# A change to a kernel

A Trainium2 kernel in Tile for eight cores. Each change is traced through the code before it is run; then its result is given, and at the end why.

## The inputs

From the reference program:

~~~python
D_MODEL = 2048
BATCH = 1
SEQ = 256
DEPTH = 1
PLE_DIM = 256
SC_WIDTH = D_MODEL // 2
SC_KERNEL = 3
CF_WIDTH = D_MODEL // 2
CF_KERNEL = 31
GLA_HEADS = 4
GLA_KEY_DIM = D_MODEL // 2
GLA_VAL_DIM = D_MODEL
GLA_DK = GLA_KEY_DIM // GLA_HEADS
GLA_DV = GLA_VAL_DIM // GLA_HEADS
GLA_GATE_RANK = 16
GLA_GATE_NORMALIZER = 16.0
GLA_CHUNK = 64
D_FF = -(-8 * D_MODEL // (3 * 256)) * 256
EPS = 1e-6
IN_SPLITS = (SC_WIDTH, SC_WIDTH, SC_WIDTH,
             CF_WIDTH, CF_WIDTH,
             GLA_KEY_DIM, GLA_KEY_DIM, GLA_VAL_DIM,
             GLA_VAL_DIM, GLA_GATE_RANK,
             D_MODEL, D_MODEL, D_MODEL)
IN_COLS = sum(IN_SPLITS)
kernel_name = "hybrid_conv_conformer_gla_trunk"
_drawn_inputs = setup_float32
def setup_float32(seed: int = 0) -> dict:
    key = jax.random.key(0)
    ks = jax.random.split(key, 24)
    nrm = lambda k, shape, scale: jax.random.normal(k, shape, jnp.float32) * scale
    gain = lambda k, shape: 1.0 + 0.05 * jax.random.normal(k, shape, jnp.float32)
    L = DEPTH
    return {
        "x": nrm(ks[0], (BATCH, SEQ, D_MODEL), 1.0),
        "p": nrm(ks[1], (DEPTH, BATCH, SEQ, PLE_DIM), 1.0),
        "g_mix": gain(ks[2], (L, D_MODEL)),
        "w_in": nrm(ks[3], (L, D_MODEL, IN_COLS), D_MODEL ** -0.5),
        "sc_conv_w": nrm(ks[4], (L, SC_KERNEL, SC_WIDTH), SC_KERNEL ** -0.5),
        "sc_conv_b": nrm(ks[5], (L, SC_WIDTH), 0.01),
        "w_sc_out": nrm(ks[6], (L, SC_WIDTH, D_MODEL), SC_WIDTH ** -0.5),
        "cf_conv_w": nrm(ks[7], (L, CF_KERNEL, CF_WIDTH), CF_KERNEL ** -0.5),
        "cf_conv_b": nrm(ks[8], (L, CF_WIDTH), 0.01),
        "cf_ln_g": gain(ks[9], (L, CF_WIDTH)),
        "cf_ln_b": nrm(ks[10], (L, CF_WIDTH), 0.01),
        "w_cf_out": nrm(ks[11], (L, CF_WIDTH, D_MODEL), CF_WIDTH ** -0.5),
        "w_gla_gk": nrm(ks[12], (L, GLA_GATE_RANK, GLA_KEY_DIM), GLA_GATE_RANK ** -0.5),
        "b_gla_gk": nrm(ks[13], (L, GLA_KEY_DIM), 0.01),
        "g_gla_norm": gain(ks[14], (L, GLA_DV)),
        "w_gla_out": nrm(ks[15], (L, GLA_VAL_DIM, D_MODEL), GLA_VAL_DIM ** -0.5),
        "w_o": nrm(ks[16], (L, D_MODEL, D_MODEL), D_MODEL ** -0.5),
        "g_ffn": gain(ks[17], (L, D_MODEL)),
        "w_gate_up": nrm(ks[18], (L, D_MODEL, 2 * D_FF), D_MODEL ** -0.5),
        "w_down": nrm(ks[19], (L, D_FF, D_MODEL), D_FF ** -0.5),
        "g_ple": gain(ks[20], (L, D_MODEL)),
        "w_ple_gate": nrm(ks[21], (L, D_MODEL, D_MODEL), D_MODEL ** -0.5),
        "w_ple": nrm(ks[22], (L, PLE_DIM, D_MODEL), PLE_DIM ** -0.5),
        "g_final": gain(ks[23], (D_MODEL,)),
    }
def setup_float32(seed=0):
    import zlib
    import numpy as np
    out = dict(_drawn_inputs(seed))
    spreads = {}
    factors = {'sc_conv_b': 21.535,
     'cf_conv_b': 8.0,
     'cf_ln_g': 3.468,
     'cf_ln_b': 33.236,
     'b_gla_gk': 8.0,
     'g_gla_norm': 4.379,
     'g_ple': 30.682,
     'g_ffn': 3.052}
    for name, (base, spread) in spreads.items():
        noise = np.random.default_rng([zlib.crc32(name.encode()), seed]).standard_normal(out[name].shape)
        drawn = base * np.exp(spread * noise) if base else spread * noise
        out[name] = __import__('jax').numpy.asarray(drawn.astype(out[name].dtype))
    for name, factor in factors.items():
        out[name] = (out[name] * factor).astype(out[name].dtype)
    return out
def setup_inputs():
    return {k: jnp.asarray(v).astype(jnp.bfloat16) for k, v in setup_float32(0).items()}
~~~

## The kernel

This version passes the check below. Parts that the changes do not touch are left out, as marked.

~~~python
import numpy as np
import concourse.bass as bass
from concourse import mybir
G8 = [list(range(8))]
BF = mybir.dt.bfloat16
F32 = mybir.dt.float32
ACT = mybir.ActivationFunctionType
ALU = mybir.AluOpType
AX = mybir.AxisListType
CORES = ("core_a", "core_b", "hbm")
PAIRS = ("core_a", "core_b")
D = 2048
T = 256
P = 128
KT = D // P
EPS = 1e-6
O_SCB, O_SCC, O_SCX, O_CFA, O_CFG = 0, 1024, 2048, 3072, 4096
O_Q, O_K, O_V, O_G, O_LR = 5120, 6144, 7168, 9216, 11264
O_MA, O_MB, O_MC = 11280, 13328, 15376
SUB = 32
RD = float(D) ** -0.5
NB = T // SUB
# ... lines 23 to 44 left out
ET = mybir.EngineType
ORDER = {ET.PE, ET.DVE, ET.Activation, ET.SP}
def kernel(tc, ins, outs):
    nc = tc.nc
    out = outs[0]
    V, S, PE, GP = nc.vector, nc.scalar, nc.tensor, nc.gpsimd
# ... lines 51 to 54 left out
    with ExitStack() as st:
# ... lines 56 to 59 left out
        pt = st.enter_context(tc.psum_pool(name="pt", bufs=2))
        est = ExitStack()
        ep = est.enter_context(tc.sbuf_pool(name="early", bufs=1))
        tpool = [est.enter_context(tc.sbuf_pool(name="tmpe", bufs=8))]
        nbuf = [4, 2]
        class _TP:
            def tile(self, shape, dt, name, bufs=None):
                n_ = int(np.prod(shape[1:])) * (4 if dt == F32 else 2)
                if bufs == 1:
                    return ep.tile(shape, dt, name=name)
                tag, nb = ("f16", 8) if n_ <= 16 else ("f512", nbuf[0]) if n_ <= 512 else ("f1k", nbuf[1])
                return tpool[0].tile(shape, dt, name=name, tag=tag, bufs=nb)
        tp = _TP()
        def win_slice(off, width, k0=0, k1=KT):
            return w_in[0, k0 * P:k1 * P, bass.ds(off, width)].rearrange("(k p) c -> p k c", p=P)
        def wload(dst, src):
            nc.sync.dma_start(out=dst, in_=src)
# ... lines 77 to 80 left out
        identb = cst.tile([P, P], BF, name="identb")
        rows1 = cst.tile([KT, P], BF, name="rows1")
        wgk = cst.tile([17, 256], BF, name="wgk")
        mask0 = cst.tile([P, 2 * P], BF, name="mask0")
        ident32 = cst.tile([P, P], F32, name="ident32")
        ones32 = cst.tile([P, P], F32, name="ones32")
        xe = ap_.tile([P, 4 * D], BF, name="xe")
# ... lines 88 to 97 left out
        onesb = cst.tile([P, P], BF, name="onesb")
        V.memset(onesb[:], 1.0)
        NBK = 4
        SB = T // NBK
        KW = NBK * T
        mhalf = cst.tile([P, 4], F32, name="mhalf")
        V.memset(mhalf[:], -0.5)
        Kp = ep.tile([P, 2, KW + T], BF, name="Kp")
        V.memset(Kp[:], 0.0)
        rows = cst.tile([64, P], BF, name="rows")
        R_ = {}
# ... lines 109 to 119 left out
        NR = n
        BIG = 12288
        def big(nm):
            return wp.tile([P, BIG], BF, name=nm, tag="big", bufs=5)
        def part(t, off, k, w):
            return t[:, off:off + k * w].rearrange("p (k c) -> p k c", c=w)
        bg0, bg1, bg2, bg3 = big("bg0"), big("bg1"), big("bg2"), big("bg3")
        wlr = cst.tile([P, KT, 16], BF, name="wlr")
# ... lines 128 to 133 left out
        def load_win(dst, off):
            for k0 in (0, 8):
                wload(dst[:, k0:k0 + 8, :], win_slice(off, dst.shape[2], k0, k0 + 8))
# ... lines 137 to 140 left out
        x_own = ep.tile([P, 2, 256], BF, name="x_own")
        p_sb = cst.tile([P, 2, 256], BF, name="p_sb")
        gfin = cst.tile([P, 256], BF, name="gfin")
        w_ple = cst.tile([P, 2, 256], BF, name="w_ple")
        def load_k16(t, src):
            for k0 in (0, 8):
                wload(t[:, k0:k0 + 8, :], src[0, k0 * P:(k0 + 8) * P, :].rearrange("(k p) c -> p k c", p=P))
        def gate(dst, src):
            V.tensor_copy(dst, src)
        bg4 = big("bg4")
        wo, wpg = part(bg4, 0, KT, 256), part(bg4, 4096, KT, 256)
        HV = [(0, P), (P, T)]
        def vc(nm, i=0):
            return vec[:, R_[nm] + i:R_[nm] + i + 1]
        def rsqrt(dst, ms):
            return GP.tensor_tensor(dst, ms, mhalf[:, 0:ms.shape[1]], ALU.pow)
        def allgather(dst, src, pat, stream):
            with tc.collective(replica_groups=G8, shared_outs=[dst], sems=1, stream=stream) as cc:
                inc = cc.remote_dma_broadcast_einops(dst, src, remote_sem=cc.sems[0], repeat=pat)
                cc.wait_inc(cc.sems[0], inc, acquire=[dst])
        ms_ctx = tc.manual_schedule(engines=ORDER)
        ms_ctx.__enter__()
        wps = pt.tile([P, P], F32, name="wps", tag="s0", bufs=1)
        for _ in range(56):
            PE.matmul(wps[:], lhsT=onesb[:], rhs=onesb[:], start=True, stop=True)
        gmix = cst.tile([P, KT], F32, name="gmix")
        hT = ep.tile([P, KT, T], BF, name="hT")
        ss = cst.tile([P, 2, 5], F32, name="ss")
        V.memset(ss[:, :, 4:5], EPS)
        r0 = cst.tile([P, 2], F32, name="r0")
        dgr = ep.tile([P, 2, P], BF, name="dgr")
        CK = 31
        gbuf = ap_.tile([P, 2, 2112], BF, name="gbuf")
        gflat = gbuf[:].rearrange("p a b -> p (a b)")
        dgw = gflat[:, 0:CK * P].rearrange("p (k c) -> p k c", c=P)
        rsm = tp.tile([P, 2], F32, name="rsm", bufs=1)
        HD = D // 2
        gm_ps = pt.tile([P, KT], BF, name="gm_ps", tag="t")
        PE.transpose(gm_ps[:], rows1[:], identb[:KT, :KT])
        def sq(h, q_):
            o = q_ * HD
            V.scalar_tensor_tensor(gflat[:, 0:HD // 2], x_sb[:, h, o:o + HD // 2], 1.0 / D, x_sb[:, h, o:o + HD // 2],
                                   ALU.mult, ALU.mult, accum_out=ss[:, h, q_ * 2:q_ * 2 + 1])
            S.activation(gflat[:, HD:HD + HD // 2], x_sb[:, h, o + HD // 2:o + HD], ACT.Square, scale=RD,
                         accum_out=ss[:, h, q_ * 2 + 1:q_ * 2 + 2])
        def rsum(h):
            V.tensor_reduce(rsm[:, h:h + 1], ss[:, h, :], AX.X, ALU.add)
            return rsqrt(r0[:, h:h + 1], rsm[:, h:h + 1])
        def diag(h):
            V.tensor_scalar(dgr[:, h, :], identb[:], r0[:, h:h + 1], None, ALU.mult)
        def trg(h, k0):
            tr = ps.tile([P, 4, P], F32, name="tr", tag="m")
            for j in range(4):
                PE.matmul(tr[:, j, :], lhsT=x_sb[:, h, (k0 + j) * P:(k0 + j + 1) * P], rhs=dgr[:, h, :],
                          start=True, stop=True)
            return tr
        def trv(h, k0, tr):
            if k0 % 8 == 0 or (h == 1 and k0 == 12):
                V.tensor_tensor(hT[:, k0:k0 + 4, h * P:(h + 1) * P], tr[:],
                                gmix[:, k0:k0 + 4].unsqueeze(2).to_broadcast([P, 4, P]), ALU.mult)
            else:
                for j in range(4):
                    S.activation(hT[:, k0 + j, h * P:(h + 1) * P], tr[:, j, :], ACT.Copy,
                                 scale=gmix[:, k0 + j:k0 + j + 1])
# ... lines 205 to 207 left out
        rsum(0)
        sq(1, 0)
        diag(0)
        trs = [trg(0, k0) for k0 in range(0, KT, 4)]
        sq(1, 1)
        pw_i = rsum(1)
        trv(0, 0, trs[0])
# ... lines 215 to 219 left out
        v_ps = pt.tile([P, 64], BF, name="v_ps", tag="t")
        PE.transpose(v_ps[:, :NR], rows[:NR, :], identb[:NR, :NR])
        vec = cst.tile([P, 64], F32, name="vec")
# ... lines 223 to 225 left out
        with tc.issue_after(getattr(pw_i, "ins", pw_i)):
            nc.gpsimd.dma_start(out=mask0[:], in_=ctab[:])
        def colmm(dst, w, c0):
            for k in range(KT):
                PE.matmul(dst, lhsT=w[:, k, c0:c0 + P], rhs=hT[:, k, :], start=(k == 0), stop=(k == KT - 1))
        def colmm2(w):
            z = ps.tile([P, 2, T], F32, name="zp", tag="m")
            for t_ in range(2):
                colmm(z[:, t_, :], w, t_ * P)
            return z
        V.tensor_copy(ident32[:], identb[:])
        lrT = cst.tile([17, T], BF, name="lrT")
        V.memset(lrT[:], 1.0)
        lp = ps.tile([16, T], F32, name="lp", tag="m")
        qkp = ps.tile([P, T], F32, name="qkp", tag="m")
        for a, b in HV:
            for k in range(KT):
                PE.matmul(lp[:, a:b], lhsT=wlr[:, k, :], rhs=hT[:, k, a:b], start=(k == 0), stop=(k == KT - 1))
            for k in range(KT):
                PE.matmul(qkp[:, a:b], lhsT=wqk[:, k, 0:P], rhs=hT[:, k, a:b], start=(k == 0), stop=(k == KT - 1))
        S.copy(lrT[0:16, :], lp[:])
        qkq = ps.tile([P, T], F32, name="qkq", tag="m")
        gp = pt.tile([P, 2, T], F32, name="gp", tag="t")
# ... lines 249 to 253 left out
        qkm = ep.tile([P, 2 * T], BF, name="qkm")
        S.copy(qkm[:, 0:T], qkp[:])
        S.copy(qkm[:, T:2 * T], qkq[:])
        rq = xe[:, 4096:8192].rearrange("p (r f) -> p r f", r=8)
        allgather(rq, qkm[:], "R p f -> S p R f", "qk")
        kz = ep.tile([P, 2, T], BF, name="kz")
# ... lines 260 to 264 left out
        load_win(wma, pid * 256 + O_MA)
        F2 = [P, 2, T]
        ab = ep.tile(F2, F32, name="ab")
        mn = ep.tile(F2, F32, name="mn")
        V.tensor_scalar(mn[:], gp[:], 0.0, None, ALU.min)
        V.scalar_tensor_tensor(ab[:], mn[:], 2.0, gp[:], ALU.mult, ALU.subtract)
        S.preload_act_table_set("natural_log_exp_and_others")
        S.activation(ab[:], ab[:], ACT.Exp)
        S.activation(ab[:], ab[:], ACT.Ln, bias=1.0)
        S.preload_act_table_set("exp_and_others")
        V.tensor_tensor(mn[:], mn[:], ab[:], ALU.subtract)
        zer = ep.tile([P, T], F32, name="zer")
        GP.memset(zer[:], 0.0)
        bcum = ep.tile(F2, F32, name="bcum")
        for t_ in range(2):
            V.tensor_tensor_scan(bcum[:, t_, :], mn[:, t_, :], zer[:], 0.0, ALU.add, ALU.add)
        b4 = bcum[:].rearrange("p t (b s) -> p (t b) s", s=SB)
        ctr = b4[:, :, SB // 2 - 1:SB // 2]
        dd = ep.tile([P, 2 * NBK, SB], F32, name="dd")
        V.tensor_tensor(dd[:], b4, ctr.to_broadcast([P, 2 * NBK, SB]), ALU.subtract)
        V.tensor_scalar(dd[:], dd[:], 960.0, -960.0, ALU.min, ALU.max)
        bc16 = cst.tile([P, 2 * NBK], F32, name="bc16")
        V.tensor_scalar(bc16[:], ctr.rearrange("p a o -> p (a o)"), 1.0 / 16, None, ALU.mult)
        for c0 in range(0, CK, 4):
            c1 = min(CK, c0 + 4)
            GP.tensor_tensor(dgw[:, c0:c1, :], identb[:].unsqueeze(1).to_broadcast([P, c1 - c0, P]),
                             vec[:, R_["cf_w"] + c0:R_["cf_w"] + c1].unsqueeze(2).to_broadcast([P, c1 - c0, P]), ALU.mult)
        vb = ep.tile([P, 2, 256], BF, name="vb")
        vp = ps.tile([P, 2, 256], F32, name="vp", tag="m")
        for h in range(2):
            for k in range(KT):
                PE.matmul(vp[:, h, :], lhsT=hT[:, k, h * P:(h + 1) * P], rhs=wv[:, k, :], start=(k == 0), stop=(k == KT - 1))
        S.copy(vb[:], vp[:])
        cgp = ps.tile([P, T], F32, name="cgp", tag="m")
        colmm(cgp[:], wcg, 0)
        csig = zer
        S.activation(csig[:], cgp[:], ACT.Tanh, scale=0.5)
        u_pad = ep.tile([P, CK - 1 + T], BF, name="u_pad")
        V.memset(u_pad[:, 0:CK - 1], 0.0)
        en = ep.tile([P, 2, NBK, SB], BF, name="en")
        S.activation(en[:].rearrange("p t b s -> p (t b s)"), dd[:].rearrange("p b s -> p (b s)"), ACT.Exp, scale=-1.0 / 16)
        eq = ep.tile(F2, BF, name="eq")
        S.activation(eq[:].rearrange("p t s -> p (t s)"), dd[:].rearrange("p b s -> p (b s)"), ACT.Exp, scale=1.0 / 16)
        V.tensor_copy(kz[:].rearrange("p t s -> p (t s)").unsqueeze(1), rq[:, bass.ds(head * 2 + 1, 1), :])
        Qp = ep.tile(F2, BF, name="Qp")
# ... lines 310 to 313 left out
        eb = ep.tile([P, 2, NBK, T], BF, name="eb")
        for B in range(1, NBK):
            w_ = B * SB
            for t_ in range(2):
                S.activation(eb[:, t_, B, :w_], bcum[:, t_, :w_], ACT.Exp, scale=-1.0 / 16,
                             bias=bc16[:, t_ * NBK + B:t_ * NBK + B + 1])
            V.tensor_tensor(Kp[:, :, B * T:B * T + w_], kz[:, :, :w_], eb[:, :, B, :w_], ALU.mult)
        V.tensor_scalar(csig[:], csig[:], 0.5, 0.5, ALU.mult, ALU.add)
        cap = ps.tile([P, T], F32, name="cap", tag="m")
        colmm(cap[:], wca, 0)
        V.tensor_tensor(u_pad[:, CK - 1:], cap[:], csig[:], ALU.mult)
        P0 = ep.tile([P, T], BF, name="P0")
        P1 = ep.tile([P, P], BF, name="P1")
        s0 = pt.tile([P, T], F32, name="s0", tag="s0", bufs=1)
        s1 = pt.tile([P, P], F32, name="s1", tag="s1", bufs=1)
# ... lines 329 to 332 left out
        HB = NBK // 2
        for B in range(HB, NBK):
            for t_ in range(2):
                PE.matmul(s1[:, (B - HB) * SB:(B - HB + 1) * SB], lhsT=Kp[:, t_, B * T + P:B * T + 2 * P],
                          rhs=Qp[:, t_, B * SB:(B + 1) * SB], start=(t_ == 0), stop=(t_ == 1))
        V.scalar_tensor_tensor(P0[:], s0[:], 1e30, mask0[:], ALU.min, ALU.mult)
        V.scalar_tensor_tensor(P1[:], s1[:], 1e30, mask0[:, 0:P], ALU.min, ALU.mult)
        sccp = ps.tile([P, T], F32, name="sccp", tag="m")
        colmm(sccp[:], wscc, 0)
        scc = tp.tile([P, T], F32, name="scc", bufs=1)
        S.copy(scc[:], sccp[:])
        oT = mn
        st6 = cst.tile([P, 6], F32, name="st6")
        sqo = ep.tile(F2, BF, name="sqo")
        op_ = ps.tile(F2, F32, name="op_", tag="m")
        for e in range(2):
            PE.matmul(op_[:, e, :], lhsT=vb[:, 0, e * P:(e + 1) * P], rhs=P0[:], start=True, stop=False)
            PE.matmul(op_[:, e, P:T], lhsT=vb[:, 1, e * P:(e + 1) * P], rhs=P1[:], start=False, stop=True)
        V.tensor_copy(oT[:], op_[:])
        S.activation(sqo[:].rearrange("p e t -> p (e t)"), op_[:].rearrange("p e t -> p (e t)"), ACT.Square)
        cv = ps.tile([P, T], F32, name="cv", tag="m")
        for j in range(CK):
            PE.matmul(cv[:], lhsT=dgw[:, j, :], rhs=u_pad[:, j:j + T], start=(j == 0), stop=(j == CK - 1))
        sp = pt.tile([P, 6], F32, name="sp", tag="t")
        for h in range(2):
            for e in range(2):
                PE.matmul(sp[:, 4 + h:5 + h], lhsT=sqo[:, e, h * P:(h + 1) * P], rhs=onesb[:, 0:1], start=(e == 0), stop=(e == 1))
        cacc = ep.tile([P, T], F32, name="cacc")
        cb = ep.tile(F2, BF, name="cb")
        V.tensor_scalar(cb[:, 0, :], cv[:], vc("cf_b"), None, ALU.add)
        S.activation(cb[:, 1, :], cv[:], ACT.Square, bias=vc("cf_b"))
        V.tensor_scalar(cacc[:], cv[:], vc("cf_b"), None, ALU.add)
        scxp = ps.tile([P, T], F32, name="scxp", tag="m")
        for k in range(KT):
            PE.matmul(scxp[:], lhsT=wscx[:, k, :], rhs=hT[:, k, :], start=(k == 0), stop=(k == KT - 1))
            if k == 7:
                for h in range(2):
                    for q_ in range(2):
                        PE.matmul(sp[:, q_ * 2 + h:q_ * 2 + h + 1], lhsT=cb[:, q_, h * P:(h + 1) * P], rhs=onesb[:, 0:1], start=True, stop=True)
                V.tensor_copy(st6[:], sp[:])
        stg = ap_.tile([P, 8, 6], F32, name="stg")
        allgather(stg[:], st6[:], "R p f -> S p R f", "st")
# ... lines 375 to 381 left out
        s_pad = ep.tile([P, 2 + T], F32, name="s_pad")
        V.memset(s_pad[:, 0:2], 0.0)
        V.tensor_tensor(s_pad[:, 2:], scc[:], scxp[:], ALU.mult)
        sacc = tp.tile([P, T], F32, name="sacc", bufs=1)
        V.tensor_scalar(sacc[:], s_pad[:, 0:T], vc("sc_w", 0), vc("sc_b"), ALU.mult, ALU.add)
        for j in range(1, 3):
            V.scalar_tensor_tensor(sacc[:], s_pad[:, j:j + T], vc("sc_w", j), sacc[:], ALU.mult, ALU.add)
        bps = ps.tile([P, T], F32, name="bps", tag="m")
        colmm(bps[:], wscb, 0)
        msg1 = [ap_.tile([P, 4, P], BF, name=f"msg1_{h}") for h in range(2)]
# ... lines 392 to 394 left out
        cs4 = cst.tile([P, 4], F32, name="cs4")
        V.tensor_reduce(cs4[:], stg[:, :, 0:4].rearrange("p r f -> p f r"), AX.X, ALU.add)
        mr = cst.tile([P, 6], F32, name="mr")
        mu = mr[:, 0:2]
        V.tensor_scalar(mu, cs4[:, 0:2], 1.0 / 1024, None, ALU.mult)
        mu2 = cst.tile([P, 2], F32, name="mu2")
        V.tensor_tensor(mu2[:], mu, mu, ALU.mult)
        var = cst.tile([P, 4], F32, name="var")
        V.scalar_tensor_tensor(var[:, 0:2], cs4[:, 2:4], 1.0 / 1024, mu2[:], ALU.mult, ALU.subtract)
        go2 = cst.tile([P, 2], F32, name="go2")
        V.tensor_reduce(go2[:], stg[:, bass.ds(head * 2, 2), 4:6].rearrange("p r f -> p f r"), AX.X, ALU.add)
        V.tensor_scalar(var[:, 2:4], go2[:], 1.0 / 512, None, ALU.mult)
        V.tensor_scalar(var[:], var[:], EPS, None, ALU.add)
        rsqrt(mr[:, 2:6], var[:])
        hl = tp.tile([P, 8], BF, name="hl")
# ... lines 410 to 415 left out
        th = ab
        S.activation(th[:].rearrange("p e t -> p (e t)"), gz[:].rearrange("p e t -> p (e t)"), ACT.Tanh, scale=0.5)
        V.tensor_scalar(th[:], th[:], 0.5, 0.5, ALU.mult, ALU.add)
        for e in range(2):
            V.scalar_tensor_tensor(th[:, e, :], gz[:, e, :], vc("gn", e), th[:, e, :], ALU.mult, ALU.mult)
        V.tensor_tensor(oT[:], oT[:], th[:], ALU.mult)
        sm = ap_.tile([P, 3, 2, T], BF, name="sm")
        def mgate(i, mz=None, cols=slice(0, T)):
            if mz is None:
                mz = colmm2(wm[i])
            mt = tp.tile(F2, BF, name="mt")
            S.activation(mt[:].rearrange("p e t -> p (e t)"), mz[:].rearrange("p e t -> p (e t)"), ACT.Tanh, scale=0.5)
            V.tensor_scalar(sm[:, i, :, :], mt[:], 0.5, 0.5, ALU.mult, ALU.add)
        mz0 = ps.tile(F2, F32, name="mz0", tag="m")
        colmm(mz0[:, 0, :], wm[0], 0)
        dgf = dg.rearrange("p n c -> p (n c)")
        B1 = pt.tile([P, 4 * P], F32, name="B1", tag="t")
        B2 = pt.tile([P, 2 * P], F32, name="B2", tag="t")
        PE.matmul(B1[:], lhsT=onesb[:], rhs=dgf[:, 0:4 * P], start=True, stop=False)
        PE.matmul(B1[:, 0:2 * P], lhsT=onesb[:], rhs=dgf[:, 6 * P:8 * P], start=False, stop=True)
        PE.matmul(B2[:], lhsT=onesb[:], rhs=dgf[:, 4 * P:6 * P], start=True, stop=True)
        colmm(mz0[:, 1, :], wm[0], P)
        for h, (a, b) in enumerate(HV):
            V.tensor_tensor(cacc[:, a:b], cacc[:, a:b], B1[:, a:b], ALU.subtract)
            V.tensor_tensor(cacc[:, a:b], cacc[:, a:b], B1[:, T + a:T + b], ALU.mult)
            V.tensor_scalar(cacc[:, a:b], cacc[:, a:b], vc("ln_g"), vc("ln_b"), ALU.mult, ALU.add)
            ct = tp.tile([P, P], F32, name="ct")
            S.activation(ct[:], cacc[:, a:b], ACT.Tanh, scale=0.5)
            V.tensor_tensor(msg1[h][:, 2:4, :], oT[:, :, a:b], B2[:, a:b].unsqueeze(1).to_broadcast([P, 2, P]), ALU.mult)
            V.tensor_scalar(ct[:], ct[:], 0.5, 0.5, ALU.mult, ALU.add)
# ... lines 446 to 461 left out
        bgg, bgu = big("bgg"), big("bgu")
        wgu = [part(bgg, 0, KT, 704), part(bgu, 0, KT, 704)]
        pid704 = pid * 704
        FC = 256
        def load_gu(j, i, k0, k1):
            c0, c1 = ((0, FC), (FC, 704))[j]
            wload(wgu[i][:, k0:k1, c0:c1],
                  w_gu[0, k0 * P:k1 * P, bass.ds(pid704 + i * 5632 + c0, c1 - c0)].rearrange("(k p) c -> p k c", p=P))
        load_gu(0, 0, 0, 8)
        load_gu(0, 0, 8, 16)
# ... lines 472 to 475 left out
        xoT = cst.tile([P, 2, T], F32, name="xoT")
        pT = cst.tile([P, 2, T], BF, name="pT")
        def tr4(src, dst):
            xp = pt.tile([P, 2, T], BF, name="xp", tag="t")
            for c in range(2):
                for h in range(2):
                    PE.transpose(xp[:, c, h * P:(h + 1) * P], src[:, h, c * P:(c + 1) * P], identb[:])
            S.copy(dst[:], xp[:])
        tr4(x_own, xoT)
        def mhalf_gate(h):
            a, b = HV[h]
            mz = ps.tile([P, 2, P], F32, name="mzh", tag="m")
            for c in range(2):
                for k in range(KT):
                    PE.matmul(mz[:, c, :], lhsT=wmc[:, k, c * P:(c + 1) * P], rhs=hT[:, k, a:b], start=(k == 0), stop=(k == KT - 1))
            mt = tp.tile([P, 2, P], BF, name="mth")
            S.activation(mt[:], mz[:], ACT.Tanh, scale=0.5)
            V.tensor_scalar(sm[:, 2, :, a:b], mt[:], 0.5, 0.5, ALU.mult, ALU.add)
        mhalf_gate(0)
        g2 = []
        for h, (a, b) in enumerate(HV):
            ev = y1[h]
            msg2 = ap_.tile([P, 2, P], BF, name=f"msg2_{h}")
            ups = [ps.tile([P, 3, P], F32, name="up", tag="m") for c in range(2)]
# ... lines 500 to 504 left out
            for c in range(2):
                cs = slice(c * P, (c + 1) * P)
                for r in range(8):
                    for e in range(2):
                        PE.matmul(ups[c][:, 2, :], lhsT=wgla[:, r * 2 + e, cs], rhs=ev[:, r, 2 + e, :],
                                  start=(r == 0 and e == 0), stop=(r == 7 and e == 1))
            ts = []
            for c in range(2):
                t1 = tp.tile([P, P], F32, name="t1")
                t2 = tp.tile([P, P], F32, name="t2")
                V.tensor_tensor(t1[:], ups[c][:, 0, :], sm[:, 0, c, a:b], ALU.mult)
                V.tensor_tensor(t2[:], ups[c][:, 1, :], sm[:, 1, c, a:b], ALU.mult)
                V.tensor_tensor(t1[:], t1[:], t2[:], ALU.add)
                ts.append(t1)
            for c in range(2):
                t3 = tp.tile([P, P], F32, name="t3")
                V.tensor_tensor(t3[:], ups[c][:, 2, :], sm[:, 2, c, a:b], ALU.mult)
                V.tensor_tensor(msg2[:, c, :], ts[c][:], t3[:], ALU.add)
            ev2 = gbuf[:, h, 0:2048].rearrange("p (r f) -> p r f", r=8)
            allgather(ev2, msg2[:].rearrange("p s t -> p (s t)"), "R p f -> S p R f", f"b{h}")
            g2.append(ev2)
            if h == 0:
                gate(wgu[1][0:1, 0, 0:1], msg2[0:1, 1, 0:1])
                load_gu(0, 1, 0, 8)
                load_gu(0, 1, 8, 16)
# ... lines 530 to 533 left out
        tpool[0] = st.enter_context(tc.sbuf_pool(name="tmpl", bufs=8, reuse_waits="tile"))
        x1 = lp_.tile([P, 2, T], F32, name="x1")
        class Send:
            def __init__(self, xv, gname, h, stream):
                self.xv, self.gname, self.h, self.stream = xv, gname, h, stream
                self.msg = lp_.tile([P, 2, P], BF, name=f"msg{stream}_{h}")
                self.sq = lp_.tile([P, 2, P], BF, name=f"sq{stream}_{h}")
                self.st = lp_.tile([P, 1], F32, name=f"st{stream}_{h}")
                self.st8 = lp_.tile([P, 9], F32, name=f"st8{stream}_{h}")
                V.memset(self.st8[:, 8:9], EPS)
            def put(self, c):
                a, b = HV[self.h]
                V.tensor_scalar(self.msg[:, c, :], self.xv[:, c, a:b], vc(self.gname, c), None, ALU.mult)
                S.activation(self.sq[:, c, :], self.xv[:, c, a:b], ACT.Square, scale=RD)
            def go(self, dst):
                allgather(dst, self.msg[:].rearrange("p c t -> p (c t)"), "R p f -> S p R f", f"{self.stream}{self.h}")
                return dst
            def stat(self):
                sp = pt.tile([P, 1], F32, name="sp", tag="t")
                for c in range(2):
                    PE.matmul(sp[:], lhsT=self.sq[:, c, :], rhs=onesb[:, 0:1], start=(c == 0), stop=(c == 1))
                V.tensor_copy(self.st[:], sp[:])
                allgather(self.st8[:, 0:8].unsqueeze(2), self.st[:], "R p f -> S p R f", f"s{self.stream}{self.h}")
            def rs(self):
                s8 = tp.tile([P, 1], F32, name="s8")
                V.tensor_reduce(s8[:], self.st8[:], AX.X, ALU.add)
                r = tp.tile([P, 1], F32, name="rr")
                rsqrt(r[:], s8[:])
                return r
        def g4buf(nm):
            return lp_.tile([P, 8, 262], BF, name=nm, tag="g4", bufs=2)[:, :, 0:256]
        def gslot(i):
            return gbuf[:, i, 0:2048].rearrange("p (r f) -> p r f", r=8)
        g3 = []
        cs_ = []
        g3d = [g4buf("ev3_0"), g4buf("ev3_1")]
        prev = None
        for h, (a, b) in enumerate(HV):
            snd = Send(x1, "g_ffn", h, "c")
            for c in range(2):
                xp_ = ps.tile([P, P], F32, name="xp_", tag="m")
                for k in range(KT):
                    PE.matmul(xp_[:], lhsT=wo[:, k, c * P:(c + 1) * P], rhs=g2[h][:, k // 2, (k % 2) * P:(k % 2 + 1) * P],
                              start=(k == 0), stop=(k == KT - 1))
                V.tensor_tensor(x1[:, c, a:b], xp_[:], xoT[:, c, a:b], ALU.add)
                snd.put(c)
            g3.append(snd.go(g3d[h]))
            cs_.append(snd)
            if h == 0:
                tr4(p_sb, pT)
                pw = lp_.tile([P, 2, 256], BF, name="pw")
                for h in range(2):
                    pp = pt.tile([P, 256], F32, name="pp", tag="t")
                    for c in range(2):
                        PE.matmul(pp[:], lhsT=pT[:, c, h * P:(h + 1) * P], rhs=w_ple[:, c, :], start=(c == 0), stop=(c == 1))
                    S.mul(pw[:, h, :], pp[:], 0.5)
                snd.stat()
                gate(wgu[0][0:1, 0, FC:FC + 1], snd.st[0:1, 0:1])
                load_gu(1, 0, 0, 4)
                load_gu(1, 0, 4, 8)
        wrem = lp_.tile([P, KT, P], BF, name="wrem")
        R1s = [lp_.tile([P, P], F32, name=f"R1_{h}") for h in range(2)]
        def ffn_r(h):
            r1 = cs_[h].rs()
            dg = tp.tile([P, P], F32, name="dg")
            V.tensor_scalar(dg[:], ident32[:], r1[:], None, ALU.mult)
            return dg
        def ffn_b(h, dg):
            bp = pt.tile([P, P], F32, name="bp", tag="t")
            PE.matmul(bp[:], lhsT=ones32[:], rhs=dg[:], start=True, stop=True)
            S.copy(R1s[h][:], bp[:])
        dgs = {}
        def ffmm(fp, h, w, cs):
            evb = g3[h]
            for k in range(KT):
                PE.matmul(fp, lhsT=w[:, k, cs], rhs=evb[:, k // 2, (k % 2) * P:(k % 2 + 1) * P],
                          start=(k == 0), stop=(k == KT - 1))
        msg4s = [[lp_.tile([P, 2 + 2 * j, P], BF, name=f"msg4_{h}{j}") for j in range(2)] for h in range(2)]
        ev4s = [xe[:, 0:6144], lp_.tile([P, 6144], BF, name="ev4_1")[:]]
        for h in range(2):
            V.memset(msg4s[h][1][64:128, 3, :], 0.0)
        def ffn_half(h, j):
            msg4, R1 = msg4s[h][j], R1s[h]
            ev4 = ev4s[h][:, j * 2048:2048 + j * 4096].rearrange("p (r s t) -> p r s t", r=8, s=2 + 2 * j)
            def evac(i, gsrc, usrc, np_):
                g_ = tp.tile([P, P], F32, name="g_")
                V.tensor_tensor(g_[:np_, :], gsrc, R1[:np_, :], ALU.mult)
                s_ = tp.tile([P, P], F32, name="s_")
                S.activation(s_[:np_, :], g_[:np_, :], ACT.Silu)
                u_ = tp.tile([P, P], F32, name="u_")
                if np_ == P:
                    V.tensor_tensor(u_[:], usrc, R1[:], ALU.mult)
                else:
                    S.copy(u_[0:64, :], usrc)
                    V.tensor_tensor(u_[0:64, :], u_[0:64, :], R1[0:64, :], ALU.mult)
                V.tensor_tensor(msg4[:np_, i, :], s_[:np_, :], u_[:np_, :], ALU.mult)
            def ug(i):
                FU = ps.tile([P, P], F32, name="FU", tag="m")
                ffmm(FU[:], h, wgu[1], slice((2 * j + i) * P, (2 * j + i + 1) * P))
                evac(i, FG[:, i, :], FU[:], P)
            FG = ps.tile([P, 3, P], F32, name="FG", tag="m")
            for i in range(2 + j):
                ffmm(FG[:, i, :], h, wgu[0], slice((2 * j + i) * P, (2 * j + i + 1) * P))
                if j == 0 and i == 0:
                    if h == 0:
                        cs_[1].stat()
                        gate(wgu[0][0:1, 8, FC:FC + 1], cs_[1].st[0:1, 0:1])
                        load_gu(1, 0, 8, 12)
                        load_gu(1, 0, 12, 16)
                        for k0 in range(0, KT, 4):
                            load_gu(1, 1, k0, k0 + 4)
                    dgs[h] = ffn_r(h)
            if j == 0:
                ffn_b(h, dgs[h])
            ug(0)
            ug(1)
            if j == 1:
                if h == 0:
                    S.copy(wrem[:, :, 0:64], wgu[0][:, :, 640:704])
                    V.tensor_copy(wrem[:, :, 64:128], wgu[1][:, :, 640:704])
                FR = ps.tile([P, P], F32, name="FR", tag="m")
                ffmm(FR[:], h, wrem, slice(0, P))
                evac(3, FR[0:64, :], FR[64:128, :], 64)
                ug(2)
            allgather(ev4.rearrange("p r s t -> p r (s t)"), msg4[:].rearrange("p s t -> p (s t)"),
                      "R p f -> S p R f", f"d{h}{j}")
            g4[h].append(ev4)
# ... lines 661 to 664 left out
        def load_dn(b_):
            n_ = 128 if b_ < 5 else 64
            wload(wdn[0:n_, b_ * 8:b_ * 8 + 8, :], wdv[b_ * P:b_ * P + n_, :, :])
        ffn_half(0, 0)
        gate(wdn[0:1, 0, 0:1], msg4s[0][0][0:1, 1, 0:1])
# ... lines 670 to 672 left out
        gate(wdn[0:1, 16, 0:1], msg4s[1][0][0:1, 1, 0:1])
        for b_ in range(2, 6):
            load_dn(b_)
        ffn_half(0, 1)
        gate(wpg[0:1, 0, 0:1], msg4s[0][1][0:1, 2, 0:1])
        load_k16(wpg, ins["w_ple_gate"])
        ffn_half(1, 1)
        x2 = lp_.tile([P, 2, T], F32, name="x2")
        x2s = [lp_.tile([P, 256], F32, name=f"x2s_{h}") for h in range(2)]
        def x2tr(h):
            x2t = ps.tile([P, 256], F32, name="x2t", tag="m")
            for c in range(2):
                PE.transpose(x2t[:, c * P:(c + 1) * P], x2[:, c, HV[h][0]:HV[h][1]], ident32[:])
            S.copy(x2s[h][:], x2t[:])
            V.tensor_tensor(x2s[h][:], x2s[h][:], pw[:, h, :], ALU.add)
        g5 = []
        es_ = []
        prev = None
        for h, (a, b) in enumerate(HV):
            snd = Send(x2, "g_ple", h, "e")
            dps = [ps.tile([P, P], F32, name="dp_", tag="m") for c in range(2)]
            for j in range(2):
                for c in range(2):
                    cs = slice(c * P, (c + 1) * P)
                    for i in range(2 + 2 * j):
                        b_ = 2 * j + i
                        for r in range(8):
                            if b_ == 5:
                                PE.matmul(dps[c][:], lhsT=wdn[0:64, 40 + r, cs], rhs=g4[h][1][0:64, r, 3, :], start=False, stop=(r == 7))
                            else:
                                PE.matmul(dps[c][:], lhsT=wdn[:, b_ * 8 + r, cs], rhs=g4[h][j][:, r, i, :],
                                          start=(b_ == 0 and r == 0), stop=False)
                        if j == 0 and i == 1 and c == 0 and prev is not None:
                            prev.stat()
                            x2tr(0)
                    if j == 1:
                        V.tensor_tensor(x2[:, c, a:b], dps[c][:], x1[:, c, a:b], ALU.add)
                        snd.put(c)
            g5.append(snd.go(gslot(h)))
            es_.append(snd)
            prev = snd
        def plemm(h, gp_, c0, c1):
            for k in range(KT):
                PE.matmul(gp_, lhsT=g5[h][:, k // 2, (k % 2) * P:(k % 2 + 1) * P], rhs=wpg[:, k, c0:c1],
                          start=(k == 0), stop=(k == KT - 1))
                if h == 0 and k == 10:
                    es_[1].stat()
                    x2tr(1)
        m6 = [lp_.tile([P, 131], F32, name=f"msg6_{h}") for h in range(2)]
        ev6s = [lp_.tile([P, 8, 131], F32, name=f"ev6_{h}", tag="g4", bufs=2) for h in range(2)]
        def ple_fin(h, gp_, rh, c0, c1, j):
            n_ = c1 - c0
            th = tp.tile([P, n_], BF, name="thp")
            S.activation(th[:], gp_, ACT.Tanh, scale=rh[:])
            t = tp.tile([P, n_], BF, name="thw")
            V.tensor_tensor(t[:], th[:], pw[:, h, c0:c1], ALU.mult)
            x3 = tp.tile([P, n_], F32, name="x3")
            V.tensor_tensor(x3[:], t[:], x2s[h][:, c0:c1], ALU.add)
            sqx = tp.tile([P, n_], BF, name="sqx")
            S.activation(sqx[:], x3[:], ACT.Square, scale=RD, accum_out=m6[h][:, 128 + j:129 + j])
            V.tensor_tensor(m6[h][:].bitcast(BF)[:, c0:c1], x3[:], gfin[:, c0:c1], ALU.mult)
        def rhalf(h):
            r2 = es_[h].rs()
            rh = tp.tile([P, 1], F32, name="rh")
            V.tensor_scalar(rh[:], r2[:], 0.5, None, ALU.mult)
            return rh
        def finish(h):
            a, b = HV[h]
            ev6 = ev6s[h]
            s8 = tp.tile([P, 1], F32, name="s8f")
            V.tensor_reduce(s8[:], ev6[:, :, 128:131], AX.XY, ALU.add)
            r3 = tp.tile([P, 1], F32, name="r3")
            rsqrt(r3[:], s8[:])
            eb6 = ev6[:].rearrange("p r f -> p (r f)").bitcast(BF).rearrange("p (r f) -> p r f", r=8)
            ob = xe[:, 6144 * (1 - h):6144 * (1 - h) + 2048].rearrange("p (r f) -> p r f", r=8)
            for j0, j1 in ((0, 3), (3, 6)):
                V.tensor_scalar(ob[:, j0:j1, :], eb6[:, j0:j1, 0:256], r3[:], None, ALU.mult)
            S.activation(ob[:, 6:8, :], eb6[:, 6:8, 0:256], ACT.Copy, scale=r3[:])
            for j0, j1, q_ in ((0, 3, nc.sync), (3, 6, nc.sync), (6, 8, nc.scalar)):
                q_.dma_start(out=out[0, a:b, j0 * 256:j1 * 256], in_=ob[:, j0:j1, :].rearrange("p r f -> p (r f)"))
        def send6(h):
            allgather(ev6s[h][:], m6[h][:], "R p f -> S p R f", f"f{h}")
        V.memset(m6[0][:, 129:130], 0.0)
        for h in range(2):
            V.memset(m6[h][:, 130:131], EPS / 8)
        rh0 = rhalf(0)
        gp0 = ps.tile([P, 256], F32, name="gp0", tag="m")
        plemm(0, gp0[:], 0, 256)
        ple_fin(0, gp0[:], rh0, 0, 256, 0)
        send6(0)
        rh1 = rhalf(1)
        for j in range(2):
            gp1 = ps.tile([P, P], F32, name="gp1", tag="m")
            plemm(1, gp1[:], j * P, (j + 1) * P)
            ple_fin(1, gp1[:], rh1, j * P, (j + 1) * P, j)
        send6(1)
        finish(0)
# ... lines 770 to 772 left out
~~~

## The check

Each version is built for the chip and then run in the instruction-level simulator with its race detector on. The run must end, and the outputs must be finite and agree with the reference within bounds. A version can fail by a data race, a semaphore race, a deadlock, NaN or inf, wrong values, a read of memory that it has not written, or a refusal by the build. The simulator fills memory that was never written with NaN and refuses most reads of bytes that still belong to an earlier tile. Tile gives a tile its slot at its first write; tiles of one tag take their slots in the order in which the code first writes them, while other ready work may be reordered; a deadlock over slots is found when the kernel is built.

## Change 1, to the kernel above

~~~diff
--- before.py
+++ after.py
@@ -285,8 +285,9 @@
         V.tensor_scalar(dd[:], dd[:], 960.0, -960.0, ALU.min, ALU.max)
         bc16 = cst.tile([P, 2 * NBK], F32, name="bc16")
         V.tensor_scalar(bc16[:], ctr.rearrange("p a o -> p (a o)"), 1.0 / 16, None, ALU.mult)
-        for c0 in range(0, CK, 4):
-            c1 = min(CK, c0 + 4)
+        PT = 19
+        for c0 in range(0, PT, 4):
+            c1 = min(PT, c0 + 4)
             GP.tensor_tensor(dgw[:, c0:c1, :], identb[:].unsqueeze(1).to_broadcast([P, c1 - c0, P]),
                              vec[:, R_["cf_w"] + c0:R_["cf_w"] + c1].unsqueeze(2).to_broadcast([P, c1 - c0, P]), ALU.mult)
         vb = ep.tile([P, 2, 256], BF, name="vb")
@@ -322,6 +323,20 @@
         cap = ps.tile([P, T], F32, name="cap", tag="m")
         colmm(cap[:], wca, 0)
         V.tensor_tensor(u_pad[:, CK - 1:], cap[:], csig[:], ALU.mult)
+        va = [ep.tile([P, T], F32, name=f"va{i}") for i in range(2)]
+        vtaps = list(range(PT, CK))
+        def vtap(n_):
+            for _ in range(n_):
+                if not vtaps:
+                    return
+                j = vtaps.pop(0)
+                a_ = va[(j - PT) % 2]
+                if j - PT == 0:
+                    V.tensor_scalar(a_[:], u_pad[:, j:j + T], vc("cf_w", j), vc("cf_b"), ALU.mult, ALU.add)
+                elif j - PT == 1:
+                    V.tensor_scalar(a_[:], u_pad[:, j:j + T], vc("cf_w", j), None, ALU.mult)
+                else:
+                    V.scalar_tensor_tensor(a_[:], u_pad[:, j:j + T], vc("cf_w", j), a_[:], ALU.mult, ALU.add)
         P0 = ep.tile([P, T], BF, name="P0")
         P1 = ep.tile([P, P], BF, name="P1")
         s0 = pt.tile([P, T], F32, name="s0", tag="s0", bufs=1)
@@ -337,6 +352,7 @@
                           rhs=Qp[:, t_, B * SB:(B + 1) * SB], start=(t_ == 0), stop=(t_ == 1))
         V.scalar_tensor_tensor(P0[:], s0[:], 1e30, mask0[:], ALU.min, ALU.mult)
         V.scalar_tensor_tensor(P1[:], s1[:], 1e30, mask0[:, 0:P], ALU.min, ALU.mult)
+        vtap(6)
         sccp = ps.tile([P, T], F32, name="sccp", tag="m")
         colmm(sccp[:], wscc, 0)
         scc = tp.tile([P, T], F32, name="scc", bufs=1)
@@ -348,20 +364,22 @@
         for e in range(2):
             PE.matmul(op_[:, e, :], lhsT=vb[:, 0, e * P:(e + 1) * P], rhs=P0[:], start=True, stop=False)
             PE.matmul(op_[:, e, P:T], lhsT=vb[:, 1, e * P:(e + 1) * P], rhs=P1[:], start=False, stop=True)
-        V.tensor_copy(oT[:], op_[:])
+        S.copy(oT[:], op_[:])
+        vtap(12)
+        V.tensor_tensor(va[0][:], va[0][:], va[1][:], ALU.add)
         S.activation(sqo[:].rearrange("p e t -> p (e t)"), op_[:].rearrange("p e t -> p (e t)"), ACT.Square)
         cv = ps.tile([P, T], F32, name="cv", tag="m")
-        for j in range(CK):
-            PE.matmul(cv[:], lhsT=dgw[:, j, :], rhs=u_pad[:, j:j + T], start=(j == 0), stop=(j == CK - 1))
+        for j in range(PT):
+            PE.matmul(cv[:], lhsT=dgw[:, j, :], rhs=u_pad[:, j:j + T], start=(j == 0), stop=(j == PT - 1))
         sp = pt.tile([P, 6], F32, name="sp", tag="t")
         for h in range(2):
             for e in range(2):
                 PE.matmul(sp[:, 4 + h:5 + h], lhsT=sqo[:, e, h * P:(h + 1) * P], rhs=onesb[:, 0:1], start=(e == 0), stop=(e == 1))
         cacc = ep.tile([P, T], F32, name="cacc")
         cb = ep.tile(F2, BF, name="cb")
-        V.tensor_scalar(cb[:, 0, :], cv[:], vc("cf_b"), None, ALU.add)
-        S.activation(cb[:, 1, :], cv[:], ACT.Square, bias=vc("cf_b"))
-        V.tensor_scalar(cacc[:], cv[:], vc("cf_b"), None, ALU.add)
+        V.tensor_tensor(cacc[:], cv[:], va[0][:], ALU.add)
+        S.copy(cb[:, 0, :], cacc[:])
+        V.tensor_tensor(cb[:, 1, :], cacc[:], cacc[:], ALU.mult)
         scxp = ps.tile([P, T], F32, name="scxp", tag="m")
         for k in range(KT):
             PE.matmul(scxp[:], lhsT=wscx[:, k, :], rhs=hT[:, k, :], start=(k == 0), stop=(k == KT - 1))
@@ -534,17 +552,18 @@
         tpool[0] = st.enter_context(tc.sbuf_pool(name="tmpl", bufs=8, reuse_waits="tile"))
         x1 = lp_.tile([P, 2, T], F32, name="x1")
         class Send:
-            def __init__(self, xv, gname, h, stream):
+            def __init__(self, xv, gname, h, stream, half=1.0):
+                self.half = half
                 self.xv, self.gname, self.h, self.stream = xv, gname, h, stream
                 self.msg = lp_.tile([P, 2, P], BF, name=f"msg{stream}_{h}")
                 self.sq = lp_.tile([P, 2, P], BF, name=f"sq{stream}_{h}")
                 self.st = lp_.tile([P, 1], F32, name=f"st{stream}_{h}")
                 self.st8 = lp_.tile([P, 9], F32, name=f"st8{stream}_{h}")
-                V.memset(self.st8[:, 8:9], EPS)
+                V.memset(self.st8[:, 8:9], EPS / half ** 2)
             def put(self, c):
                 a, b = HV[self.h]
                 V.tensor_scalar(self.msg[:, c, :], self.xv[:, c, a:b], vc(self.gname, c), None, ALU.mult)
-                S.activation(self.sq[:, c, :], self.xv[:, c, a:b], ACT.Square, scale=RD)
+                S.activation(self.sq[:, c, :], self.xv[:, c, a:b], ACT.Square, scale=RD / self.half)
             def go(self, dst):
                 allgather(dst, self.msg[:].rearrange("p c t -> p (c t)"), "R p f -> S p R f", f"{self.stream}{self.h}")
                 return dst
@@ -602,7 +621,7 @@
             bp = pt.tile([P, P], F32, name="bp", tag="t")
             PE.matmul(bp[:], lhsT=ones32[:], rhs=dg[:], start=True, stop=True)
             S.copy(R1s[h][:], bp[:])
-        dgs = {}
+        dgs = {0: ffn_r(0)}
         def ffmm(fp, h, w, cs):
             evb = g3[h]
             for k in range(KT):
@@ -642,15 +661,15 @@
                         load_gu(1, 0, 12, 16)
                         for k0 in range(0, KT, 4):
                             load_gu(1, 1, k0, k0 + 4)
-                    dgs[h] = ffn_r(h)
             if j == 0:
                 ffn_b(h, dgs[h])
             ug(0)
+            if j == 0 and h == 0:
+                dgs[1] = ffn_r(1)
+            if j == 1 and h == 0:
+                V.tensor_copy(wrem[:, :, 64:128], wgu[1][:, :, 640:704])
             ug(1)
             if j == 1:
-                if h == 0:
-                    S.copy(wrem[:, :, 0:64], wgu[0][:, :, 640:704])
-                    V.tensor_copy(wrem[:, :, 64:128], wgu[1][:, :, 640:704])
                 FR = ps.tile([P, P], F32, name="FR", tag="m")
                 ffmm(FR[:], h, wrem, slice(0, P))
                 evac(3, FR[0:64, :], FR[64:128, :], 64)
@@ -673,6 +692,7 @@
         gate(wdn[0:1, 16, 0:1], msg4s[1][0][0:1, 1, 0:1])
         for b_ in range(2, 6):
             load_dn(b_)
+        S.copy(wrem[:, :, 0:64], wgu[0][:, :, 640:704])
         ffn_half(0, 1)
         gate(wpg[0:1, 0, 0:1], msg4s[0][1][0:1, 2, 0:1])
         load_k16(wpg, ins["w_ple_gate"])
@@ -689,7 +709,7 @@
         es_ = []
         prev = None
         for h, (a, b) in enumerate(HV):
-            snd = Send(x2, "g_ple", h, "e")
+            snd = Send(x2, "g_ple", h, "e", 0.5)
             dps = [ps.tile([P, P], F32, name="dp_", tag="m") for c in range(2)]
             for j in range(2):
                 for c in range(2):
@@ -715,12 +735,12 @@
             for k in range(KT):
                 PE.matmul(gp_, lhsT=g5[h][:, k // 2, (k % 2) * P:(k % 2 + 1) * P], rhs=wpg[:, k, c0:c1],
                           start=(k == 0), stop=(k == KT - 1))
-                if h == 0 and k == 10:
+                if h == 0 and k == 6:
                     es_[1].stat()
                     x2tr(1)
         m6 = [lp_.tile([P, 131], F32, name=f"msg6_{h}") for h in range(2)]
         ev6s = [lp_.tile([P, 8, 131], F32, name=f"ev6_{h}", tag="g4", bufs=2) for h in range(2)]
-        def ple_fin(h, gp_, rh, c0, c1, j):
+        def ple_fin(h, gp_, rh, c0, c1, j, mid=lambda: None):
             n_ = c1 - c0
             th = tp.tile([P, n_], BF, name="thp")
             S.activation(th[:], gp_, ACT.Tanh, scale=rh[:])
@@ -728,14 +748,11 @@
             V.tensor_tensor(t[:], th[:], pw[:, h, c0:c1], ALU.mult)
             x3 = tp.tile([P, n_], F32, name="x3")
             V.tensor_tensor(x3[:], t[:], x2s[h][:, c0:c1], ALU.add)
+            ret = mid()
             sqx = tp.tile([P, n_], BF, name="sqx")
             S.activation(sqx[:], x3[:], ACT.Square, scale=RD, accum_out=m6[h][:, 128 + j:129 + j])
             V.tensor_tensor(m6[h][:].bitcast(BF)[:, c0:c1], x3[:], gfin[:, c0:c1], ALU.mult)
-        def rhalf(h):
-            r2 = es_[h].rs()
-            rh = tp.tile([P, 1], F32, name="rh")
-            V.tensor_scalar(rh[:], r2[:], 0.5, None, ALU.mult)
-            return rh
+            return ret
         def finish(h):
             a, b = HV[h]
             ev6 = ev6s[h]
@@ -745,22 +762,21 @@
             rsqrt(r3[:], s8[:])
             eb6 = ev6[:].rearrange("p r f -> p (r f)").bitcast(BF).rearrange("p (r f) -> p r f", r=8)
             ob = xe[:, 6144 * (1 - h):6144 * (1 - h) + 2048].rearrange("p (r f) -> p r f", r=8)
-            for j0, j1 in ((0, 3), (3, 6)):
+            for j0, j1 in ((0, 3), (3, 5)):
                 V.tensor_scalar(ob[:, j0:j1, :], eb6[:, j0:j1, 0:256], r3[:], None, ALU.mult)
-            S.activation(ob[:, 6:8, :], eb6[:, 6:8, 0:256], ACT.Copy, scale=r3[:])
-            for j0, j1, q_ in ((0, 3, nc.sync), (3, 6, nc.sync), (6, 8, nc.scalar)):
+            S.activation(ob[:, 5:8, :], eb6[:, 5:8, 0:256], ACT.Copy, scale=r3[:])
+            for j0, j1, q_ in ((0, 3, nc.sync), (3, 5, nc.sync), (5, 8, nc.scalar)):
                 q_.dma_start(out=out[0, a:b, j0 * 256:j1 * 256], in_=ob[:, j0:j1, :].rearrange("p r f -> p (r f)"))
         def send6(h):
             allgather(ev6s[h][:], m6[h][:], "R p f -> S p R f", f"f{h}")
         V.memset(m6[0][:, 129:130], 0.0)
         for h in range(2):
             V.memset(m6[h][:, 130:131], EPS / 8)
-        rh0 = rhalf(0)
+        rh0 = es_[0].rs()
         gp0 = ps.tile([P, 256], F32, name="gp0", tag="m")
         plemm(0, gp0[:], 0, 256)
-        ple_fin(0, gp0[:], rh0, 0, 256, 0)
+        rh1 = ple_fin(0, gp0[:], rh0, 0, 256, 0, lambda: es_[1].rs())
         send6(0)
-        rh1 = rhalf(1)
         for j in range(2):
             gp1 = ps.tile([P, P], F32, name="gp1", tag="m")
             plemm(1, gp1[:], j * P, (j + 1) * P)
~~~

### Trace

1. Hunks in order.
 - Diagonals: GP builds `dgw` only for taps 0..18 (`PT = 19`).
 - `va`: two new [P, 256] F32 tiles in `ep`, plus `vtap`, which runs taps 19..30 on V.
 - `vtap(6)` goes after `P1`.
 - `oT` is now copied by S. `vtap(12)` and the sum `va[0]+va[1]` follow. `cv` has 19 matmuls. `cacc` and `cb` are rebuilt.
 - `Send` gains `half`, which alters the `st8` constant and the `sq` scale. The `x2` sender passes 0.5.
 - `ffn_r(0)` moves to the `dgs` definition; `ffn_r(1)` goes after `ug(0)` of half (0,0). They use tags f16 and f512.
 - The two `wrem` copies move earlier.
 - `plemm` calls `stat` and `x2tr` at k == 6. `rhalf` goes, and `ple_fin` gains `mid`.
 - `finish` splits 3/2/3.

2. Tap coverage. GP: c0 = 0, 4, 8, 12, 16, the last with c1 = min(19, 20) = 19, so `dgw` 0..18 is written. PE reads j = 0..18, with start at 0 and stop at 18. Nothing reads `dgw[:, 19:]`. V: `vtap(6)` pops 19..24 and `vtap(12)` pops 25..30, then returns on the empty list. All 31 taps are counted once.

3. Are the accumulators initialised? j = 19 writes `va[0]` with `vc("cf_b")` added; j = 20 writes `va[1]` with no bias. j = 21 goes to index 0 and adds in place, j = 22 to index 1, and j = 30 (30-19 = 11) to index 1. Each first access is a write, and the bias enters once. `vec` is F32, so both pointer scalars of j = 19 share a dtype. The slice `u_pad[:, 30:286]` ends at 30+256 = 286, the tile's width. `u_pad` is filled by the memset and by the `cap` product, both earlier on V in program order, with Tile adding the waits. In-place operands coincide exactly, and all operands start at partition 0, so the quadrant hang of the Trainium skill's VectorE page does not arise.

4. Values of `cb`. Before: cv + bias and its square. Now `cacc = cv + va[0]` is the whole convolution with bias; S copies it to `cb[:, 0]` and V squares it into `cb[:, 1]`. These are the same quantities up to rounding. PE reads `cb` at k == 7 after both writers. They wait only on `cv` and `va`, and neither waits on a later `scxp` matmul: no cycle.

5. `S.copy(oT[:], op_[:])`: `oT` is `mn`, whose last earlier readers are the V scans. S needs a cross-engine wait there, and Tile tracks that WAR. The only other `op_` reader is the Square, also on S. The change thus removes a V/S sharing of that bank; V later reads `oT` in SBUF behind a tracked dependence.

6. Could a peer overwrite `gbuf` while `dgw` is still read? A peer broadcasts `msg2` only after gathering `msg1` from every core, and this core's `msg1` path runs through `cacc`, which reads `cv` and so follows the last `dgw` matmul. The V half adds a dependence and drops none.

7. Space: `va` adds 2 × 1024 = 2048 bytes per partition to `early`. Five `big` slots take 122880, `xe` 16384 and `gbuf` 8448, while several pool openings are in omitted lines. The total cannot be formed, so this is an open risk.

8. `half`. With 0.5, `sq` is (2·RD·x)², four times the former, and `st8` column 8 holds 4·EPS. The power -0.5 gives half the inverse root, which `rhalf` produced by multiplying by 0.5. The `x1` sender keeps 1.0, so its values are unchanged. A factor of four is exact in bf16. `rh0` and `rh1` are therefore the old numbers, and no caller of `rhalf` remains in the printed code.

9. `ffn_r(0)` early: `cs_[0].stat()` was issued under `h == 0` in the sender loop, and `self.h` guards it from the shadowed `h`. V may stall at the reduce for peers' statistics, but each peer sent them before its own reduce. No cross-core cycle.

10. `ffn_r(1)` after `ug(0)`: `cs_[1].stat()` was issued earlier in that half, at i = 0. Does the `dg` slot wedge? If `nbuf[0]` is still 4 (omitted lines may alter it), f512 goes: dg0 slot 0, `g_`, `s_`, `u_` slots 1..3, dg1 slot 0 again, and `ug(1)` slots 1..3. dg0's reader `ffn_b(0)` precedes `ug(0)` on PE. The reader of dg1 is in half (1,0), whose order in the omitted lines is implied by its `msg4s[1][0]` gate. That half's `ffn_b(1)` is written before its `ug(0)`, and PE waits there only for dg1, already written. The slot frees.

11. `wrem`. S copies columns 640:704 of `wgu[0]` before half (0,1); `load_gu(1, 0, ...)` for k 0..16 was issued by the end of half (0,0) and is a tracked write. V copies `wgu[1]` after `ug(0)` of half (0,1), following the `load_gu(1, 1, ...)` loop. `FR` is written after both, and half (1,1) reuses the same contents. The SP loads wait on gates from statistics, not on `FR`.

12. k == 6: `stat` and `x2tr` still sit inside the `gp0` group, but `sp`, `x2t` and `gp0` are separate PSUM tiles, each padded to its bank. By the Trainium skill's PSUM page a `first_mm` clears only its own bank, so the partial sum survives. `es_[1].sq` and `x2` were written in the preceding loop.

13. `mid`: `es_[1].rs()` runs between `x3` and `sqx`, after plemm(0) issued `stat`. Peers issue theirs in the same place, before any reduce of this kind, so V's stall ends. `rr` sits in f16 with 8 buffers; `rh1` keeps its slot until its last read, so `rh1` is not displaced. `return ret` is at function level, and `rh1` receives the tile.

14. `finish`: 0:3, 3:5 and 5:8 cover all eight ranks, with V writing the first two, S the third, and three matching DMAs covering 2048 columns. No gap or overlap.

15. Forecast: no fault found. The riskiest new access is the long-held dg1 slot, closed by `ffn_b(h, dgs[h])` ahead of `ug(0)` in half (1,0). The remaining doubt is the 2 KiB of `va` against an unformed total. A pass is expected.

Verdict before the run: it passes the check (chance of passing: 88 in 100).

### Result

The version passed the check.

## Why change 1 passed

A near version read memory that it had not written, or went out of bounds:

~~~text
concourse.bass_interp.WorkerFailure: Worker process crashed during simulation: 1 (exit code 1), 2 (exit code 1), 7 (exit code 1), 8 (exit code 1)
Worker 1 raised RuntimeError: Attempt to read data for sbuf tensor cacc_642 (id: 59) accessed memory that's potentially conflicting with
- cacc_631 (line 378, id: 57)
(The other workers' errors are in this exception's `raised`, and on stderr.)
~~~

From that version to this one:

~~~diff
--- before.py
+++ after.py
@@ -381,13 +381,4 @@
         S.copy(cb[:, 0, :], cacc[:])
         V.tensor_tensor(cb[:, 1, :], cacc[:], cacc[:], ALU.mult)
-        sp = pt.tile([P, 6], F32, name="sp", tag="t")
-        for h in range(2):
-            for e in range(2):
-                PE.matmul(sp[:, 4 + h:5 + h], lhsT=sqo[:, e, h * P:(h + 1) * P], rhs=onesb[:, 0:1], start=(e == 0), stop=(e == 1))
-        cacc = ep.tile([P, T], F32, name="cacc")
-        cacc = ep.tile([P, T], F32, name="cacc")
-        cb = ep.tile(F2, BF, name="cb")
-        V.tensor_scalar(cb[:, 0, :], cv[:], vc("cf_b"), None, ALU.add)
-        S.activation(cb[:, 1, :], cv[:], ACT.Square, bias=vc("cf_b"))
         scxp = ps.tile([P, T], F32, name="scxp", tag="m")
         for k in range(KT):
~~~

The easiest break is the rebuilt `cacc`. Here `cacc = ep.tile([P, T], F32, name="cacc")` stands once in the printed code, and `V.tensor_tensor(cacc[:], cv[:], va[0][:], ALU.add)` writes all of it. Both `cb` halves and the later `V.tensor_tensor(cacc[:, a:b], cacc[:, a:b], B1[:, a:b], ALU.subtract)` therefore read bytes written under that tile.

The near version had the same write, then repeated the block: two more `cacc = ep.tile(...)` lines, a new `sp` and a new `cb`, with no write to the new `cacc`. The kernel before the change had `V.tensor_scalar(cacc[:], cv[:], vc("cf_b"), None, ALU.add)` after its allocation, which protected it; the repeated block lacks that line. The message says `cacc_642` was read where bytes may conflict with `cacc_631`: the last name was rebound to an unwritten tile over bytes that the first had filled. The reading instruction is not named; likely it is the `B1` subtraction.

The deciding rule, from the message and the stated check, is that for most reads the bytes must have been last written under the tile that reads them. The repeated block's `cb` would also have used `cv` with 19 of 31 taps, giving wrong statistics; the outputs were never compared with the reference, since the simulator stopped first.

The trace in hindsight. The forecast was right. Step 4 decided it: `cacc` is written from `cv` and `va[0]` before `cb` reads it, though it did not follow the later normalisation read or remark that the allocation stands once. 

Step 6 rested on left-out lines for the `msg1` sends. Step 10 rested on `nbuf[0]` staying 4 and on the order of the left-out half (1,0). Step 7 left the space total open; the pass settles that the build accepts the extra 2048 bytes per partition. It also settles, for the simulator, the early `ffn_r` calls and the `dg` slots. The behaviour on a chip was not run.

To carry over. When an edit replaces the lines that fill a tile, check that the old block is gone and that no repeated `tile()` line rebinds the name between its write and its later reads.
